# A change to a kernel

A Trainium2 kernel in raw Bass. Each change is traced through the code before it is run; then its result is given, and at the end why.

## The inputs

From the reference program:

~~~python
D_MODEL = 1024
BATCH = 1
SEQ = 512
DEPTH = 2
GRID_W = 64
CTX_LEN = 256
N_Q_HEADS = 8
N_KV_HEADS = 2
GROUP = N_Q_HEADS // N_KV_HEADS
HEAD_DIM = 64
ATTN_WIDTH = N_Q_HEADS * HEAD_DIM
KV_WIDTH = N_KV_HEADS * HEAD_DIM
CONV_WIDTH = D_MODEL - ATTN_WIDTH
IN_WIDTH = ATTN_WIDTH + 2 * KV_WIDTH + 2 * CONV_WIDTH
CONV_KERNEL = 31
CONV_PAD = CONV_KERNEL // 2
WINDOW = 128
BLOCK_Q = 128
SPAN = BLOCK_Q + 2 * WINDOW
D_FF = -(-8 * D_MODEL // (3 * 256)) * 256
ROPE_BASE = 10000.0
ROPE_HALF = HEAD_DIM // 2
ROPE_FREQS = HEAD_DIM // 4
EPS = 1e-6
NEG_INF = -1e30
SCALE = HEAD_DIM ** -0.5
kernel_name = "hybrid_swa_conformer_dit"
_drawn_inputs = setup_inputs
def setup_inputs(seed: int = 0) -> dict:
    key = jax.random.key(seed)
    ks = jax.random.split(key, 20)
    f32 = jnp.float32
    nrm = lambda k, shape, s: jax.random.normal(k, shape, f32) * s
    return {
        "x": nrm(ks[0], (BATCH, SEQ, D_MODEL), 1.0),
        "c": nrm(ks[1], (BATCH, D_MODEL), 1.0),
        "ctx": nrm(ks[2], (BATCH, CTX_LEN, D_MODEL), 1.0),
        "c_ctx": nrm(ks[3], (D_MODEL,), 1.0),
        "w_ada": nrm(ks[4], (DEPTH, D_MODEL, 6 * D_MODEL), D_MODEL ** -0.5),
        "b_ada": nrm(ks[5], (DEPTH, 6 * D_MODEL), 0.02),
        "g_mix": 1.0 + nrm(ks[6], (DEPTH, D_MODEL), 0.05),
        "w_in": nrm(ks[7], (DEPTH, D_MODEL, IN_WIDTH), D_MODEL ** -0.5),
        "attn_sink": nrm(ks[8], (DEPTH, N_Q_HEADS), 1.0),
        "w_dw": nrm(ks[9], (DEPTH, CONV_KERNEL, CONV_WIDTH), CONV_KERNEL ** -0.5),
        "b_dw": nrm(ks[10], (DEPTH, CONV_WIDTH), 0.02),
        "ln_g": 1.0 + nrm(ks[11], (DEPTH, CONV_WIDTH), 0.05),
        "ln_b": nrm(ks[12], (DEPTH, CONV_WIDTH), 0.02),
        "g_attn_out": 1.0 + nrm(ks[13], (DEPTH, ATTN_WIDTH), 0.05),
        "g_conv_out": 1.0 + nrm(ks[14], (DEPTH, CONV_WIDTH), 0.05),
        "w_out": nrm(ks[15], (DEPTH, D_MODEL, D_MODEL), D_MODEL ** -0.5),
        "g_ffn": 1.0 + nrm(ks[16], (DEPTH, D_MODEL), 0.05),
        "w_gate_up": nrm(ks[17], (DEPTH, D_MODEL, 2 * D_FF), D_MODEL ** -0.5),
        "w_down": nrm(ks[18], (DEPTH, D_FF, D_MODEL), D_FF ** -0.5),
        "g_final": 1.0 + nrm(ks[19], (D_MODEL,), 0.05),
    }
def setup_inputs(seed=0):
    import zlib
    import numpy as np
    out = dict(_drawn_inputs(seed))
    spreads = {}
    factors = {'attn_sink': 8.0, 'b_dw': 3.931, 'ln_b': 5.275}
    for name, (base, spread) in spreads.items():
        noise = np.random.default_rng([zlib.crc32(name.encode()), seed]).standard_normal(out[name].shape)
        drawn = base * np.exp(spread * noise) if base else spread * noise
        out[name] = __import__('jax').numpy.asarray(drawn.astype(out[name].dtype))
    for name, factor in factors.items():
        out[name] = (out[name] * factor).astype(out[name].dtype)
    return out
~~~

## The kernel

This version passes the check below. Parts that the changes do not touch are left out, as marked.

~~~python
import math
from contextlib import ExitStack
import numpy as np
import concourse.bass as bass
from concourse import mybir
F32, F32R, BF16 = mybir.dt.float32, mybir.dt.float32r, mybir.dt.bfloat16
ALU, ACT, AX = mybir.AluOpType, mybir.ActivationFunctionType, mybir.AxisListType
P = 128
D = 1024
DT = D // P
DEPTH = 2
N, L = 512, 256
T = N + L
TB, NB, LB = T // P, N // P, L // P
HEADS, KV, HD = 8, 2, 64
GRP = HEADS // KV
AW = HEADS * HD
CW = D - AW
CT = CW // P
TAPS = 31
PAD = TAPS // 2
HC = N + 2
HW = HC + L + 2
D_FF = 2816
FT = D_FF // P
CHUNKS = (8, 8, 6)
GRID_W, FREQS = 64, HD // 4
EPS = 1e-6
SCALE = HD ** -0.5
MASKED = -1e30
MODS = 6
AG = 3
AGW = MODS * D // AG
CC = N + PAD
ZW = PAD + N + PAD + L + PAD + 3
SH = 4
TG = -(-TAPS // SH)
QC = P // SH
RW = CC + L + SH * (TG - 1) + 2
# ... lines 40 to 44 left out
LAYER_COLS = n_
OFF["g_final"], OFF["cond"] = DEPTH * LAYER_COLS, DEPTH * LAYER_COLS + DT
COLS = DEPTH * LAYER_COLS + DT + 2 * DT
PHASES = [("u", 4, 8), ("qkv", 3, 8), ("ob", 2, 8), ("oa", 2, 8)]
for c_, k_ in enumerate(CHUNKS):
    PHASES += [(f"gu{c_}", k_, 8), (f"dn{c_}", 4, k_)]
PAIRS_OF = {name_: pairs_ for name_, pairs_, _ in PHASES}
FIRST, USES = {}, {}
# ... lines 53 to 58 left out
PAIRS = n_
KTILES = [k for _l in range(DEPTH) for _n, pairs, k in PHASES for _p in range(pairs)]
KEY_TILES = [[(0, 1, 4, 5)], [(0, 2, 4), (1, 5)], [(1, 3, 5), (2, 4)], [(2, 3, 4, 5)], [(4, 5)], [(4, 5)]]
MASK_AT = [(1, 1, 2), (0, 0, 2), (0, 0, 2), (0, 0, 1)]
def key_columns(tokens, tiles):
    if tiles == (0, 1, 4, 5):
        return tokens.rearrange("p (a c) -> p a c", c=2 * P)[:, 0:3:2, :]
    step = tiles[1] - tiles[0]
    if step == 1:
        return tokens[:, P * tiles[0]:P * (tiles[-1] + 1)]
    return tokens.rearrange("p (t c) -> p t c", c=P)[:, tiles[0]:tiles[-1] + 1:step, :]
def queries(layer):
    return [(g, b, [t for tiles in KEY_TILES[b] for t in tiles]) for g in range(KV)
            for b in range(TB if layer == 0 else NB)]
class Chain:
    def __init__(self, engine, sem):
        self.engine, self.sem, self.n = engine, sem, 0
    def link(self, instruction):
        instruction.then_inc(self.sem, 1)
        self.n += 1
        self.engine.wait_ge(self.sem, self.n)
def hybrid_backbone(nc, xT, params, w_ada, w_conv, w_mix, w_out, w_gu, w_dn0, w_dn1, w_dn2,
                    rope, ident_in, masks_in, out):
    with ExitStack() as ctx:
        def sb(name, shape, dt=F32):
            return ctx.enter_context(nc.sbuf_tensor(name, shape, dt))
        def sem(name):
            return ctx.enter_context(nc.semaphore(name))
        x = sb("x", [P, DT, T])
        raw = [sb(f"raw{j}", [P, DT, P]) for j in range(2)]
        wH = [sb(f"w_high{j}", [P, DT, P], F32R) for j in range(2)]
        wL = [sb(f"w_low{j}", [P, DT, P], F32R) for j in range(2)]
# ... lines 91 to 93 left out
        with ExitStack() as s:
            ada_sum_ctx = s.enter_context(nc.sbuf_tensor("ada_sum_context", [P, AGW], F32))
# ... lines 96 to 99 left out
        act_out = sb("act_out", [P, T])
# ... lines 101 to 109 left out
        cond = sb("cond", [P, DT, 32])
        cosT = sb("cosT", [P, N])
        sinT = sb("sinT", [P, N])
        ident = sb("ident", [P, P])
# ... lines 114 to 116 left out
        ones = sb("ones", [P, P])
# ... lines 118 to 126 left out
        with ExitStack() as h_scope:
            hH = h_scope.enter_context(nc.sbuf_tensor("h_high", [P, DT, HW], F32R))
            hL = h_scope.enter_context(nc.sbuf_tensor("h_low", [P, DT, HW], F32R))
            with ExitStack() as s:
                z = s.enter_context(nc.sbuf_tensor("z_padded", [P, CT, ZW], F32))
                cv = s.enter_context(nc.sbuf_tensor("conv", [P, CT, T], F32))
                K2 = s.enter_context(nc.sbuf_tensor("k_stacked", [P, KV, 2, T], F32R))
                Q2 = s.enter_context(nc.sbuf_tensor("q_stacked", [P, HEADS, T], F32R))
            with ExitStack() as s:
                conv_high = s.enter_context(nc.sbuf_tensor("conv_high", [P, CT, ZW], F32R))
                conv_low = s.enter_context(nc.sbuf_tensor("conv_low", [P, CT, T], F32R))
                s.enter_context(nc.sbuf_tensor("gap_k_stacked", [P, KV * 2 * T], F32))
                attn_high = s.enter_context(nc.sbuf_tensor("attn_high", [P, CT, T], F32R))
                attn_low = s.enter_context(nc.sbuf_tensor("attn_low", [P, CT, T], F32R))
            with ExitStack() as s:
                s.enter_context(nc.sbuf_tensor("gap_z_conv", [P, CT * (ZW + T)], F32))
                s.enter_context(nc.sbuf_tensor("gap_k", [P, KV * 2 * T + HEADS * T - 2 * SH * RW], F32))
                zr = [s.enter_context(nc.sbuf_tensor(f"z_shifted{j}", [P, SH, RW], F32)) for j in range(2)]
            with ExitStack() as s:
                ada_first = [s.enter_context(nc.sbuf_tensor(f"ada_first{j}", [P, AGW], F32)) for j in range(DT - 1)]
            with ExitStack() as s:
                s.enter_context(nc.sbuf_tensor("gap_conv", [P, CT * (ZW + T)], F32))
                ada_in_u = s.enter_context(nc.sbuf_tensor("ada_in_u", [P, AGW], F32))
            with ExitStack() as s:
                s.enter_context(nc.sbuf_tensor("gap_ff", [P, 2 * max(CHUNKS) * T], F32))
                ada_in_ff = s.enter_context(nc.sbuf_tensor("ada_in_ff", [P, AGW], F32))
            with ExitStack() as s:
                aH = s.enter_context(nc.sbuf_tensor("ff_high", [P, max(CHUNKS), T], F32R))
                aL = s.enter_context(nc.sbuf_tensor("ff_low", [P, max(CHUNKS), T], F32R))
        with ExitStack() as s:
            prob = s.enter_context(nc.sbuf_tensor("prob", [P, 3, 5 * P], F32))
            V = s.enter_context(nc.sbuf_tensor("v_tokens", [P, TB, KV * HD], F32))
            s.enter_context(nc.sbuf_tensor("gap", [P, CT * HW - 5 * P * 3 - TB * KV * HD], F32))
            aT = s.enter_context(nc.sbuf_tensor("attn_out", [P, CT, T], F32))
            s.enter_context(nc.sbuf_tensor("gap2", [P, CT * (HW - T)], F32))
            PT = s.enter_context(nc.sbuf_tensor("probT", [P, 2, 5, GRP, P], F32))
        bank = ctx.enter_context(nc.psum_tensor("banks", [P, 8, 512], F32))
        wide = bank[:].rearrange("p b n -> p (b n)")
        ADA, SMALL, BC, PTB = 4, 5, 6, 4
        probs = [prob[:, 0, :], prob[:, 1, :], prob[:, 2, :], act_out[:, 0:5 * P]]
        def score_place(u, keys):
            at = 1024 * (u % 2) + (P if len(keys) == 5 else 0)
            return wide[:, at:at + P * len(keys)]
        par_in, x_in, const_in, mask_in = sem("par_in"), sem("x_in"), sem("const_in"), sem("mask_in")
        raw_in = [sem(f"raw_in{j}") for j in range(2)]
        ada_in = [sem(f"ada_in{j}") for j in range(2)]
        first_in = [sem(f"ada_first_in{j}") for j in range(DT)]
        wd_in = [sem(f"w_conv_in{j}") for j in range(2)]
        zr_in = [sem(f"z_shifted_in{j}") for j in range(2)]
        y_out = sem("out_stored")
        w_high, w_low = sem("w_high_ready"), sem("w_low_ready")
        gemm = sem("gemm_tile_done")
        slot_free = [sem(f"slot_read_out{j}") for j in range(2)]
        consts, cond_ok, casts_ok, nsink_ok = sem("constants_set"), sem("cond_ready"), sem("casts_ready"), sem("neg_sink_ready")
        ada_mm, ada_rowed = sem("ada_unit_done"), sem("ada_rows_copied")
        ada_read = sem("ada_tile_added")
        ada_tr, ada_cols = sem("ada_rows_transposed"), sem("ada_columns_ready")
        sum_ok, tok_mm, tok_root = sem("feature_sum_ready"), sem("token_mean_done"), sem("token_root_done")
        diag_ok, bc_ok = sem("diagonal_ready"), sem("stat_broadcast_done")
# ... lines 186 to 203 left out
        def col(name, i, layer=0):
            o = (layer * LAYER_COLS if name not in ("g_final", "cond") else 0) + OFF[name] + i
            return par[:, o:o + 1]
        def streams(context):
            return [(0, N, 0)] + ([(N, T, 1)] if context else [])
        def hcols(a, b):
            return slice(a, b) if a < N else slice(a + HC - N, b + HC - N)
        def mod_cols(context):
            return [(0, 0, N), (1, HC, HW)] if context else [(0, 0, N // 2), (1, N // 2, HC)]
        def tok_cols(context, of_h):
            return [(0, 0, N)] + ([(1, *((HC, HC + L) if of_h else (N, T)))] if context else [])
        def product(slot, context):
            if context:
                return wide[:, 1024 * slot:1024 * slot + T], lambda ap: ap[:, 0:T]
            return bank[:, 2 * slot:2 * slot + 2, 0:N // 2], lambda ap: ap[:, 0:N].rearrange("p (h n) -> p h n", h=2)
        def gains(layer, which, context, k):
            return [(a, b, gain[:, layer, which, k, v:v + 1]) for a, b, v in streams(context)]
        def shift_cols(slot):
            return bank[:, 2 * slot + 1, L:L + 2]
        STATS = [(l, s) for l in range(DEPTH) for s in ("n1", "mean", "var", "cn", "an", "n2")] + [(DEPTH, "n1")]
# ... lines 224 to 240 left out
        ADA_IN = {(0, "u"): 1, (0, "qkv"): 2, (0, "gu0"): 3, (0, "gu1"): 4, (0, "dn1"): 5}
        ON_PE = ("u", "qkv")
        SUM_IN, TURN_IN = {(0, "dn0"): 3, (0, "dn1"): 4, (0, "gu2"): 5}, {(0, "qkv"): 1}
        def units_before(unit):
            return DT * (unit[0] - 3) + unit[1]
        def gates_before(layer, where):
            return layer * (CT + FT) + (CT if where == "gu" else 0)
        def ada_units(layer, name, block):
            if (layer, name) not in ADA_IN:
                return []
            blocks = 2 * PAIRS_OF[name]
            at = (0, 1, 1, 2, 3, 3, 4, 5) if name == "qkv" else [blocks // DT * k for k in range(DT)]
            return [(ADA_IN[layer, name], k) for k in range(DT) if at[k] == block]
# ... lines 254 to 264 left out
        CONV_AFTER = {("u", 6): 1, ("u", 7): 2, ("qkv", 0): 3}
        block = ctx.enter_context(nc.Block())
        @block.sync
        def _(sp):
            sp.dma_start(par[:], params).then_inc(par_in, 16)
            def load_ada(unit):
                tile, landed, _, free = ADA_PLACES[unit]
                if free:
                    sp.wait_ge(*free)
                if unit == (ADA_IN[0, "qkv"], 1):
                    sp.wait_ge(conv_mm, CT - 1)
                sp.dma_start(tile, w_ada[unit[0], unit[1]]).then_inc(landed, 16)
            for k in range(DT):
                sp.dma_start(x[:, k, :], xT[k]).then_inc(x_in, 16)
                load_ada((0, k))
                if k == 3:
                    sp.dma_start(ident[:], ident_in).then_inc(const_in, 16)
                    sp.dma_start(act_out[:, 0:2 * P], masks_in).then_inc(mask_in, 16)
            for j in range(2):
                sp.dma_start(raw[j][:].rearrange("p k m -> p (k m)"), w_mix[0, j, 0]).then_inc(raw_in[j], 16)
            sp.dma_start(cosT[:], rope[0]).then_inc(const_in, 16)
            sp.dma_start(sinT[:], rope[1]).then_inc(const_in, 16)
            for layer in range(DEPTH):
                for name, pairs, ktiles in PHASES:
                    base = FIRST[layer, name]
                    src, skip = {"u": (w_mix, 0), "qkv": (w_mix, 4), "oa": (w_out, 0), "ob": (w_out, 2),
                                 "gu0": (w_gu, 0), "gu1": (w_gu, CHUNKS[0]), "gu2": (w_gu, CHUNKS[0] + CHUNKS[1]),
                                 "dn0": (w_dn0, 0), "dn1": (w_dn1, 0), "dn2": (w_dn2, 0)}[name]
                    def load_block(i, j):
                        sp.dma_start(raw[j][:, 0:ktiles, :],
                                     src[layer, j, i + skip].rearrange("p (k m) -> p k m", m=P)).then_inc(raw_in[j], 16)
                    if (layer, name) in ADA_IN:
                        late = []
                        for i in range(pairs):
                            for j in range(2):
                                if base + i > 0:
                                    sp.wait_ge(w_low, 2 * (base + i) + j - 1)
                                    load_block(i, j)
                                for u in late:
# ... lines 304 to 307 left out
                    else:
                        with sp.Fori(0, pairs) as i:
                            for j in range(2):
                                sp.wait_ge(w_low, i * 2 + (2 * base + j - 1))
                                load_block(i, j)
            for k in range(DT):
                sp.wait_ge(y_ok, k + 1)
                sp.dma_start(out[k], x[:, k, 0:N]).then_inc(y_out, 16)
            sp.wait_ge(y_out, 16 * DT)
        @block.tensor
        def _(pe):
            mm = nc.tensor.matmul
            def ada_unit(unit):
                k = unit[1]
                tile, landed, count, _ = ADA_PLACES[unit]
                pe.wait_ge(landed, count)
                for q in range(4):
                    last = mm(bank[32 * q:32 * q + 32, ADA, :], cond[:, k, :], tile[:, 512 * q:512 * q + 512],
                              start=(k == 0), stop=(k == DT - 1), tile_position=(0, 32 * q))
                last.then_inc(ada_mm, 1)
            def ada_sum(g):
                pe.wait_ge(ada_read, DT * (g - 2))
                for v in range(2):
                    for q in range(4):
                        last = mm(bank[32 * q:32 * q + 32, ADA, :], pick[:, v, :], ada_sums[v][:, 512 * q:512 * q + 512],
                                  start=(v == 0), stop=(v == 1), tile_position=(0, 32 * q))
                last.then_inc(ada_mm, 1)
            def ada_turn(g):
                pe.wait_ge(ada_rowed, g + 1)
                for j in range(4):
                    last = nc.tensor.transpose(bank[:, SMALL, P * j:P * j + P], ada_row[g][:, P * j:P * j + P], ident[:])
                last.then_inc(ada_tr, 1)
            def sum_ready(key):
                if key[1] in ("mean", "var", "cn"):
                    pe.wait_ge(conv_sum, conv_sum_index[key] + 1)
                else:
                    pe.wait_ge(sum_ok, sum_index[key] + 1)
            def stat_tokens(key, blocks):
                sum_ready(key)
                width = mean_col[:, 0:1] if key[1] in ("n1", "n2") else mean_col[:, 1:2]
                for b in range(blocks):
                    last = mm(bank[:, SMALL, b:b + 1], ssum[:, P * b:P * b + P], width, start=True, stop=True)
                last.then_inc(tok_mm, 1)
            def stat_broadcast(key, blocks):
                if key[1] == "mean":
                    sum_ready(key)
                    pe.wait_ge(conv_ok, (CT - 1) * (key[0] + 1))
                    lat, con = ssum[:, 0:N], ssum[:, N:T]
                else:
                    pe.wait_ge(diag_ok, root_index[key] + 1)
                    if key[1] == "cn":
                        pe.wait_ge(a_ok, group_index[key[0], len(queries(key[0])) - 1] + 1)
                    if key[1] == "an":
                        pe.wait_ge(rs_ok, rs_index[key[0], "cn"] + 1)
                    lat, con = scratch[:, 0:N], scratch[:, N:T]
                last = mm(bank[:, BC, 0:N], ones[:], lat, start=True, stop=True)
                if blocks > NB:
                    last = mm(bank[:, BC + 1, 0:L], ones[:], con, start=True, stop=True)
                last.then_inc(bc_ok, 1)
# ... lines 367 to 380 left out
            def gemm_block(layer, name, i, j, ktiles, rhsH, rhsL, cols, ready=None, after=()):
                pe.wait_ge(w_low, i * 2 + (2 * FIRST[layer, name] + j + 1))
                if not isinstance(i, int) or USES[layer, name] + i > 0:
                    pe.wait_ge(slot_free[j], i + USES[layer, name])
                tile_product(j, 0, j, ktiles, rhsH, rhsL, 0, cols, ready, after)
            def conv_tile(layer, k):
# ... lines 387 to 390 left out
                if k == 1:
                    pe.wait_ge(rs_ok, rs_index[layer, "n1"] + 1)
                else:
                    pe.wait_ge(conv_ok, (CT - 1) * layer + k - 1)
# ... lines 395 to 400 left out
                last.then_inc(conv_mm, 1)
            def phase(layer, name, ktiles, rhsH, rhsL, cols, ready=None, key=None, blocks=TB):
                pairs = PAIRS_OF[name]
                with_ada = (layer, name) in ADA_IN and name in ON_PE
# ... lines 405 to 428 left out
            def out_phase(layer, name, blocks):
                high, low = (conv_high, conv_low) if name == "ob" else (attn_high, attn_low)
                for t in range(DT):
                    i, j, m = t // 4, t // 2 % 2, t % 2
                    if m == 0:
                        pe.wait_ge(w_low, 2 * (FIRST[layer, name] + i) + j + 1)
                    if t >= 2 or name == "oa":
                        pe.wait_ge(slot_free[m], USES[layer, name] + t // 2)
# ... lines 437 to 476 left out
                def turn(n):
                    u, keys = unit0 + n, qs[order[n][0]][2]
                    pe.wait_ge(prob_ok, u + 1)
                    if n:
                        pe.wait_ge(pt_ok, u)
                    else:
                        pe.wait_ge(v_ready, layer + 1)
                    for m in range(len(keys)):
                        last = nc.tensor.transpose(wide[:, 512 * PTB + P * m:512 * PTB + P * m + P],
                                                   probs[u % 4][:, P * m:P * m + P], ident[:])
                    last.then_inc(pt_ps, 1)
                def values(q, m):
                    g, b, keys = qs[q]
                    n = group_index[layer, q]
                    if m == 0:
                        pe.wait_ge(pt_ok, GRP * (n + 1))
                        if q == 0:
                            pe.wait_ge(rs_ok, rs_index[layer, "var"] + 1)
                        if n >= 2:
                            pe.wait_ge(a_ok, n - 1)
                    for odd in range(2):
                        last = mm(bank[HD * odd:HD * odd + HD, BC + n % 2, 0:2 * P], V[:, keys[m], HD * g:HD * g + HD],
                                  PT[:, n % 2, m, 2 * odd:2 * odd + 2, :].rearrange("p h q -> p (h q)"),
                                  start=(m == 0), stop=(m == len(keys) - 1), tile_position=(0, HD * odd))
                    if m == len(keys) - 1:
                        last.then_inc(pv_ok, 1)
# ... lines 503 to 516 left out
                    if n >= GRP:
                        q = n // GRP - 1
                        for m in range(len(qs[q][2])):
                            if m * GRP // len(qs[q][2]) == n % GRP:
                                values(q, m)
                for m in range(len(qs[-1][2])):
                    values(len(qs) - 1, m)
            pe.wait_ge(consts, 5)
            pe.wait_ge(cond_ok, 1)
            for k in range(DT - 1):
                ada_unit((0, k))
            stat_tokens((0, "n1"), TB)
            ada_unit((0, DT - 1))
            pe.wait_ge(const_in, 48)
            stat_broadcast((0, "n1"), TB)
            ada_turn(0)
            for layer in range(DEPTH):
                context = layer == 0
                blocks = TB if context else NB
                pe.wait_ge(sh_ok, 2 * layer + 1)
                phase(layer, "u", DT, hH, hL, mod_cols(context), (h_ok, h_index[layer, "n1"]),
                      (layer, "n1") if layer else None, TB)
                for i in range(PAIRS_OF["qkv"]):
                    for j in range(2):
                        turn = i + j == 0 and (layer, "qkv") in TURN_IN
                        keys_or_values = 2 * i + j in (0, 5)
# ... lines 543 to 566 left out
        def _(act):
            f = nc.scalar.activation
            def split_high(layer, name, i, j):
                step = 4 if name in ("oa", "ob") else 2
                done = 2 * USES[layer, name] + (2 * j + 2 if step == 4 else j + 1)
                act.wait_ge(gemm, i * step + done)
                act.wait_ge(raw_in[j], i * 16 + 16 * (FIRST[layer, name] + 2))
                k = ktiles_after(layer, name, i)
                f(wH[j][:, 0:k, :], raw[j][:, 0:k, :], ACT.Copy).then_inc(w_high, 1)
            def first_high():
                for j in range(2):
                    act.wait_ge(raw_in[j], 16)
                    f(wH[j][:], raw[j][:], ACT.Copy).then_inc(w_high, 1)
            def square(series, layer, k, src):
                n = sq_index[layer, series] + k
                if n >= 2:
                    act.wait_ge(sq_used, n - 1)
                w = src.shape[-1]
                f(sq[n % 2][:, 0:w], src, ACT.Square).then_inc(sq_ok, 1)
            def root(key, blocks):
                act.wait_ge(tok_mm, root_index[key] + 1)
                f(per_tok[:, 0, 0:blocks], bank[:, SMALL, 0:blocks], ACT.Sqrt, bias=eps[:]).then_inc(tok_root, 1)
            def copy_root(key, width):
                act.wait_ge(bc_ok, stat_index[key] + 1)
                f(rs[:, 0:width], wide[:, 512 * BC:512 * BC + width], ACT.Copy).then_inc(rs_ok, 1)
            def high(k, src, scales):
                for a, b, scale in scales:
                    last = f(hH[:, k, hcols(a, b)], src[:, a:b], ACT.Copy, scale=scale)
                last.then_inc(high_ok, 1)
            def shift_high(layer, shift):
                for at in (N, HW - 2):
                    last = f(hH[:, :, at:at + 2], mod[:, layer, shift * DT:(shift + 1) * DT, :], ACT.Copy)
                last.then_inc(sh_high, 1)
            def ada_rows(g):
                act.wait_ge(ada_mm, DT * min(g + 1, 3) + max(g - 2, 0))
                if g == 1:
                    act.wait_ge(z_ok, CT)
                f(ada_row[g], bank[:, ADA, :], ACT.Copy).then_inc(ada_rowed, 1)
            def ada_after(layer, name):
                if (layer, name) in ADA_IN and name in ON_PE:
                    ada_rows(ADA_IN[layer, name])
            def conv_copy(layer, k, width):
                act.wait_ge(conv_mm, (CT - 1) * layer + k)
                f(cv[:, k, 0:width], wide[:, 512 * BC:512 * BC + width], ACT.Identity, bias=col("b_dw", k, layer))\
                    .then_inc(conv_ok, 1)
            def conv_norm(layer, n, width):
# ... lines 613 to 624 left out
                elif n in (12, 13, 14, 15):
                    k = n - 12
                    f(conv_high[:, k, 0:width], cv[:, k, 0:width], ACT.Copy, scale=col("g_conv", k, layer)).then_inc(conv_hi, 1)
            def attention(layer, width):
                qs = queries(layer)
                order = [(q, i) for q in range(len(qs)) for i in range(GRP)]
                unit0 = GRP * group_index[layer, 0]
                def exponential(n):
                    u, (q, i) = unit0 + n, order[n]
                    w, c = P * len(qs[q][2]), u % 4
                    act.wait_ge(max_ok, u + 1)
                    if u >= 4:
                        act.wait_ge(pt_ps, u - 3)
                    f(probs[u % 4][:, 0:w], score_place(u, qs[q][2]), ACT.Exp,
                      bias=nmax[:, c:c + 1], scale=SCALE, accum_out=psums[:, c:c + 1])
                    f(esink[:, c:c + 1], col("sink", qs[q][0] * GRP + i, layer), ACT.Exp,
                      bias=nmax[:, c:c + 1]).then_inc(exp_ok, 1)
                def prob_turned(n):
                    u, (q, i) = unit0 + n, order[n]
                    group = group_index[layer, q]
                    if n >= 2 * GRP:
                        act.wait_ge(pv_ok, group - 1)
                    w = len(qs[q][2])
                    act.wait_ge(pt_ps, u + 1)
                    f(PT[:, group % 2, 0:w, i % 2 * 2 + i // 2, :],
                      wide[:, 512 * PTB:512 * PTB + P * w].rearrange("p (k q) -> p k q", k=w), ACT.Copy).then_inc(pt_ok, 1)
                act.wait_ge(v_tr, layer + 1)
                f(V[:], wide[:, 512 * PTB:512 * PTB + T].rearrange("p (t c) -> p t c", t=TB), ACT.Copy).then_inc(v_ready, 1)
                for n in range(-3, len(order)):
                    if n >= 0:
                        prob_turned(n)
                    if n + 3 < len(order):
                        exponential(n + 3)
                    if n >= 0:
                        conv_norm(layer, n, width)
            act.wait_ge(par_in, 16)
            act.wait_ge(consts, 5)
            f(cond[:, :, 0:2], par[:, OFF["cond"]:OFF["cond"] + 2 * DT].rearrange("p (k v) -> p k v", v=2),
              ACT.Silu).then_inc(cond_ok, 1)
            act.wait_ge(x_in, 16 * DT)
            for k in range(DT):
                square("x", 0, k, x[:, k, :])
            act.wait_ge(const_in, 48)
            f(identb[:], ident[:], ACT.Copy)
            act.wait_ge(mask_in, 16)
            f(maskb[:].rearrange("p m t -> p (m t)"), act_out[:, 0:2 * P], ACT.Copy).then_inc(casts_ok, 1)
            act.wait_ge(casts_ok, 1)
            root((0, "n1"), TB)
            ada_rows(0)
            first_high()
            copy_root((0, "n1"), T)
            act.wait_ge(ada_cols, 1)
            shift_high(0, 0)
            for k in range(DT):
                high(k, x[:, k, :], gains(0, 0, True, k))
            for layer in range(DEPTH):
                context = layer == 0
                width, blocks = (T, TB) if context else (N, NB)
                if layer:
                    root((layer, "n1"), TB)
                    copy_root((layer, "n1"), T)
                for i in range(PAIRS_OF["u"]):
                    split_high(layer, "u", i, 0)
                    if i == 3:
                        conv_copy(layer, 1, width)
# ... lines 690 to 698 left out
                for i in range(3):
                    for j in range(2):
                        split_high(layer, "qkv", i, j)
                        t = 2 * i + j
                        if 0 < t < 5:
                            act.wait_ge(r_ok, 5 * layer + t + 1)
                            f(Q2[0:HD, 2 * t - 2, 0:width], tmp[j][0:HD, 0:width], ACT.Copy)
                            f(Q2[HD:P, 2 * t - 1, 0:width], tmp[j][HD:P, 0:width], ACT.Copy).then_inc(qk_high, 1)
                        elif t == 0:
                            act.wait_ge(r_ok, 5 * layer + t + 1)
# ... lines 709 to 731 left out
                for t in range(DT):
# ... lines 733 to 736 left out
                    if t == 5:
                        for k in range(CT):
                            act.wait_ge(an_ok, CT * layer + k + 1)
                            f(attn_high[:, k, 0:width], aT[:, k, 0:width], ACT.Copy).then_inc(high_ok, 1)
                for t in range(DT):
                    if t % 2:
# ... lines 743 to 751 left out
                for c, tiles in enumerate(CHUNKS):
                    gu, dn = f"gu{c}", f"dn{c}"
                    ff = layer * FT + sum(CHUNKS[:c])
                    def gu_pair(i, first=False):
                        split_high(layer, gu, i, 0)
                        act.wait_ge(slot_free[0], i + (USES[layer, gu] + 1))
                        for a, b, v in streams(context):
                            last = f(act_out[:, a:b], tmp[0][:, a:b], ACT.Silu, bias=shifted[:, 0, v:v + 1])
                        last.then_inc(gate_ok, 1)
                        if first and (layer, gu) in SUM_IN:
                            ada_rows(SUM_IN[layer, gu])
                        split_high(layer, gu, i, 1)
                        act.wait_ge(ff_ok, i + (ff + 1))
                        f(aH[:, i, 0:width], tmp[1][:, 0:width], ACT.Copy).then_inc(ff_high, 1)
                    gu_pair(0, first=True)
                    with act.Fori(1, tiles - 1) as i:
                        gu_pair(i)
                    gu_pair(tiles - 1)
                    def dn_pair(i, more=True, first=False):
                        for j in range(2):
                            if more:
# ... lines 773 to 799 left out
        def _(dve):
            chain = Chain(dve, dve_self)
            tt, stt, ts = nc.vector.tensor_tensor, nc.vector.scalar_tensor_tensor, nc.vector.tensor_scalar
            def f32(ap):
                return ap.bitcast(F32)
            def split_low(layer, name, i, j):
                dve.wait_ge(w_high, i * 2 + (2 * FIRST[layer, name] + j + 3))
                k = ktiles_after(layer, name, i)
                tt(wL[j][:, 0:k, :], raw[j][:, 0:k, :], f32(wH[j][:, 0:k, :]), ALU.subtract).then_inc(w_low, 1)
            def add_square(series, layer, k, width):
                n = sq_index[layer, series] + k
                dve.wait_ge(sq_ok, n + 1)
                if k:
                    dve.wait_ge(sq_used, n)
                    tt(ssum[:, 0:width], ssum[:, 0:width], sq[n % 2][:, 0:width], ALU.add).then_inc(sq_used, 1)
                else:
                    nc.vector.tensor_copy(ssum[:, 0:width], sq[n % 2][:, 0:width]).then_inc(sq_used, 1)
            def sum_done(series, layer, tiles):
                dve.wait_ge(sq_used, sq_index[layer, series] + tiles)
                nc.vector.tensor_copy(mx[:, 0:1], ssum[:, 0:1]).then_inc(sum_ok, 1)
            def diagonal(key, blocks):
                n = root_index[key] + 1
                dve.wait_ge(tok_root, n)
                chain.link(nc.vector.reciprocal(per_tok[:, 1, 0:blocks], per_tok[:, 0, 0:blocks]))
                for b in range(blocks):
                    last = ts(diag[:, b, :], ident[:], per_tok[:, 1, b:b + 1], None, ALU.mult)
                last.then_inc(diag_ok, 1)
            def low(n, k, src, scales):
                dve.wait_ge(high_ok, n + 1)
                for a, b, scale in scales:
                    last = stt(out=hL[:, k, hcols(a, b)], in0=src[:, a:b], scalar=scale,
                               in1=f32(hH[:, k, hcols(a, b)]), op0=ALU.mult, op1=ALU.subtract)
                last.then_inc(h_ok, 1)
            def shift_low(layer, shift):
                dve.wait_ge(sh_high, 2 * layer + (1 if shift == 0 else 2))
                for at in (N, HW - 2):
                    last = tt(hL[:, :, at:at + 2], mod[:, layer, shift * DT:(shift + 1) * DT, :],
                              f32(hH[:, :, at:at + 2]), ALU.subtract)
                last.then_inc(sh_ok, 1)
            def scale_product(slot, context):
                src, like = product(slot, context)
                nc.vector.tensor_copy(shifted[:, slot, :], shift_cols(slot))
                tt(like(tmp[slot]), src, like(rs), ALU.mult).then_inc(slot_free[slot], 1)
            def ada_columns(g):
                layer, gg = g // AG, g % AG
                dve.wait_ge(ada_tr, g + 1)
                for v in range(2):
                    src = bank[:, SMALL, :].rearrange("p (j q z) -> p q j z", q=4, z=32)[:, :, :, v]
                    dst = mod[:, layer, 16 * gg:16 * gg + 16, v].rearrange("p (q j) -> p q j", q=4)
                    o = layer * LAYER_COLS + OFF["b_ada"] + 16 * gg
                    last = tt(dst, src, par[:, o:o + 16].rearrange("p (q j) -> p q j", q=4), ALU.add)
                chain.link(last)
                if gg != 1:
                    which = gg // 2
                    vec = 1 if gg == 0 else 4
                    o = layer * LAYER_COLS + OFF["g_mix" if which == 0 else "g_ffn"]
                    for v in range(2):
                        last = stt(out=gain[:, layer, which, :, v], in0=mod[:, layer, vec * DT:(vec + 1) * DT, v],
                                   scalar=1.0, in1=par[:, o:o + DT], op0=ALU.add, op1=ALU.mult)
                    chain.link(last)
                nc.vector.tensor_copy(mx[:, 1:2], mod[:, layer, 16 * gg, 0:1]).then_inc(ada_cols, 1)
            def ada_after(layer, name):
                if (layer, name) in ADA_IN:
                    ada_columns(ADA_IN[layer, name])
# ... lines 864 to 878 left out
            def update(layer, slot, use, gate, t, context):
                dve.wait_ge(slot_free[slot], use)
                for a, b, v in streams(context):
                    xt = x[:, t, a:b]
                    last = stt(out=xt, in0=bank[:, 2 * slot + (a >= N), 0:b - a],
                               scalar=mod[:, layer, bass.ds(t + gate * DT, 1), v], in1=xt, op0=ALU.mult, op1=ALU.add)
                last.then_inc(slot_free[slot], 1)
            def gate_out(layer, name, t, context):
                n = DT * layer + t
                dve.wait_ge(gemm, 2 * USES[layer, name] + t + 1)
                if n >= 2:
                    dve.wait_ge(x_added, n - 1)
                for a, b, v in streams(context):
                    last = stt(out=tmp[t % 2][:, a:b], in0=bank[:, 2 * (t % 2) + (a >= N), 0:b - a],
                               scalar=mod[:, layer, 2 * DT + t, v:v + 1], in1=rs[:, a:b], op0=ALU.mult, op1=ALU.mult)
                last.then_inc(slot_free[t % 2], 1)
            def attention(layer, width):
# ... lines 896 to 898 left out
                def row_max(n):
                    u, (q, _) = unit0 + n, order[n]
                    c = u % 4
                    dve.wait_ge(s_ok, u + 1)
                    nc.vector.reduce_max(mx[:, c:c + 1], score_place(u, qs[q][2]), AX.X).then_inc(row_ok, 1)
                def neg_max(n):
                    u, (q, i) = unit0 + n, order[n]
                    c, h = u % 4, qs[q][0] * GRP + i
                    dve.wait_ge(row_ok, u + 1)
                    ts(nmax[:, c:c + 1], mx[:, c:c + 1], -SCALE, nsink[:, layer, h:h + 1], ALU.mult, ALU.min)\
                        .then_inc(max_ok, 1)
                def add_sink(n):
                    u, c = unit0 + n, (unit0 + n) % 4
                    dve.wait_ge(exp_ok, u + 1)
                    tt(psums[:, c:c + 1], psums[:, c:c + 1], esink[:, c:c + 1], ALU.add).then_inc(sink_ok, 1)
                def invert(n):
                    u, c = unit0 + n, (unit0 + n) % 4
                    dve.wait_ge(sink_ok, u + 1)
                    nc.vector.reciprocal(psums[:, c:c + 1], psums[:, c:c + 1]).then_inc(recip_ok, 1)
                def divide(n):
                    u, w = unit0 + n, P * len(qs[order[n][0]][2])
                    dve.wait_ge(recip_ok, u + 1)
                    ts(probs[u % 4][:, 0:w], probs[u % 4][:, 0:w], psums[:, u % 4:u % 4 + 1], None, ALU.mult)\
                        .then_inc(prob_ok, 1)
                def group_out(q):
                    (g, b, _), n = qs[q], group_index[layer, q]
                    dve.wait_ge(pv_ok, n + 1)
                    nc.vector.tensor_copy(aT[:, 2 * g:2 * g + 2, P * b:P * b + P],
                                          bank[:, BC + n % 2, 0:2 * P].rearrange("p (h q) -> p h q", h=2)).then_inc(a_ok, 1)
                row_max(0)
                neg_max(0)
                for n in range(-3, len(order)):
# ... lines 931 to 940 left out
                    if n in (16, 17, 18, 19):
                        k = n - 16
                        dve.wait_ge(conv_hi, CT * layer + k + 1)
                        stt(out=conv_low[:, k, 0:width], in0=cv[:, k, 0:width], scalar=col("g_conv", k, layer),
                            in1=f32(conv_high[:, k, 0:width]), op0=ALU.mult, op1=ALU.subtract).then_inc(conv_lo, 1)
                    if n % GRP == 0 and n >= 2 * GRP:
                        group_out(n // GRP - 2)
                group_out(len(qs) - 2)
                group_out(len(qs) - 1)
            def rope(layer, t, j, context, split):
                turned = [(m + FREQS) % 32 for m in range(32)]
                r, rot = tmp[j], scratch
# ... lines 953 to 963 left out
                chain.link(stt(out=r[:, 0:N], in0=r[:, 0:N], scalar=shifted[:, j, 0:1], in1=cosT[:], op0=ALU.add,
                               op1=ALU.mult))
                tt(r[:, 0:N], r[:, 0:N], rot[:, 0:N], ALU.add).then_inc(r_ok, 1)
            dve.wait_ge(par_in, 16)
            for layer in range(DEPTH):
                o = layer * LAYER_COLS + OFF["sink"]
                ts(nsink[:, layer, :], par[:, o:o + HEADS], -1.0, None, ALU.mult).then_inc(nsink_ok, 1)
            for k in range(DT):
                add_square("x", 0, k, T)
            sum_done("x", 0, DT)
            dve.wait_ge(const_in, 48)
            dve.wait_ge(nsink_ok, DEPTH)
            diagonal((0, "n1"), TB)
            for j in range(2):
                dve.wait_ge(w_high, j + 1)
                tt(wL[j][:], raw[j][:], f32(wH[j][:]), ALU.subtract).then_inc(w_low, 1)
            ada_columns(0)
            shift_low(0, 0)
            for k in range(DT):
                low(k, k, x[:, k, :], gains(0, 0, True, k))
            for layer in range(DEPTH):
                context = layer == 0
                width, blocks = (T, TB) if context else (N, NB)
                if layer:
                    diagonal((layer, "n1"), TB)
                dve.wait_ge(rs_ok, rs_index[layer, "n1"] + 1)
                def taps(first, last):
                    if first == 0:
                        dve.wait_ge(zpad, layer + 1)
                    for j in range(first, last):
# ... lines 994 to 1026 left out
                for i in range(3):
                    for j in range(2):
                        t = 2 * i + j
                        if 0 < t < 5:
# ... lines 1031 to 1034 left out
                            tt(Q2[0:HD, 2 * t - 1, 0:width], tmp[j][HD:P, 0:width], f32(Q2[HD:P, 2 * t - 1, 0:width]),
                               ALU.subtract).then_inc(qk_ok, 1)
                        elif t == 0:
                            rope(layer, t, j, True, True)
# ... lines 1039 to 1067 left out
                for t in range(DT):
# ... lines 1069 to 1073 left out
                    if t == 4:
                        dve.wait_ge(bc_ok, stat_index[layer, "an"] + 1)
                        for k in range(CT):
                            stt(out=aT[:, k, 0:width], in0=aT[:, k, 0:width], scalar=col("g_attn", k, layer),
                                in1=wide[:, 512 * BC:512 * BC + width], op0=ALU.mult, op1=ALU.mult).then_inc(an_ok, 1)
                    if t == 6:
                        for k in range(CT):
                            dve.wait_ge(high_ok, h_index[layer, "an"] + k + 1)
                            tt(attn_low[:, k, 0:width], aT[:, k, 0:width], f32(attn_high[:, k, 0:width]),
                               ALU.subtract).then_inc(h_ok, 1)
                n = h_index[layer, "n2"]
                for t in range(DT):
# ... lines 1086 to 1100 left out
                for c, tiles in enumerate(CHUNKS):
                    gu, dn = f"gu{c}", f"dn{c}"
                    ff = layer * FT + sum(CHUNKS[:c])
                    def gu_pair(i):
# ... lines 1105 to 1119 left out
                        dve.wait_ge(ff_high, i + (ff + 1))
                        tt(aL[:, i, 0:width], tmp[1][:, 0:width], f32(aH[:, i, 0:width]), ALU.subtract).then_inc(ff_low, 1)
                        dve.wait_ge(ff_low, i + (ff + 1))
                    apart = tiles - 1 if (layer, gu) in ADA_IN else 1
# ... lines 1124 to 1130 left out
                    gu_pair(tiles - 1)
                    def dn_pair(i, more=True):
                        for j in range(2):
                            t = i * 2 + j
# ... lines 1135 to 1141 left out
                            if c == 2:
                                if layer + 1 < DEPTH:
                                    dve.wait_ge(high_ok, t + (h_index[layer + 1, "n1"] + 1))
                                    for a, b, v in streams(True):
                                        last = stt(out=hL[:, t, hcols(a, b)], in0=x[:, t, a:b],
# ... lines 1147 to 1151 left out
                                dve.wait_ge(sq_used, i * 2 + (n + j))
                                tt(ssum[:, 0:width], ssum[:, 0:width], sq[j][:, 0:width], ALU.add).then_inc(sq_used, 1)
                    if c == 2:
                        if layer + 1 < DEPTH:
# ... lines 1156 to 1168 left out
            diagonal((DEPTH, "n1"), NB)
            dve.wait_ge(bc_ok, stat_index[DEPTH, "n1"] + 1)
            for k in range(DT):
                stt(out=x[:, k, 0:N], in0=x[:, k, 0:N], scalar=col("g_final", k), in1=wide[:, 512 * BC:512 * BC + N],
# ... lines 1173 to 1185 left out
            def load_conv(layer, k):
                pool.dma_start(wD[:, k % 2].rearrange("p g m -> p (g m)"), w_conv[layer, k]).then_inc(wd_in[k % 2], 16)
# ... lines 1188 to 1227 left out
                def sum_squares(series):
                    n = sq_index[layer, series]
                    pool.wait_ge(sq_ok, n + 2)
                    nc.gpsimd.tensor_tensor(ssum[:, 0:w], sq[n % 2][:, 0:w], sq[(n + 1) % 2][:, 0:w], ALU.add)\
                        .then_inc(sq_used, 2)
                    for k in (2, 3):
                        pool.wait_ge(sq_ok, n + k + 1)
                        pool.wait_ge(sq_used, n + k)
                        nc.gpsimd.tensor_tensor(ssum[:, 0:w], ssum[:, 0:w], sq[(n + k) % 2][:, 0:w], ALU.add)\
                            .then_inc(sq_used, 1)
                    pool.wait_ge(sq_used, n + 4)
                    nc.gpsimd.tensor_copy(sum_mark[:], ssum[:, 0:1]).then_inc(conv_sum, 1)
# ... lines 1240 to 1249 left out
def ktiles_after(layer, name, i):
    p = FIRST[layer, name] + (i if isinstance(i, int) else 0) + 1
    return KTILES[min(p, PAIRS - 1)] if isinstance(i, int) else KTILES[FIRST[layer, name]]
def weight_blocks(w, outs, k_tiles):
    blocks = np.stack([np.concatenate([w[:, P * k:P * k + P, o:o + P] for k in ks], axis=2)
                       for o, ks in zip(outs, k_tiles)], axis=1)
    layers, n = blocks.shape[:2]
    return np.ascontiguousarray(blocks.reshape(layers, n // 2, 2, P, -1).transpose(0, 2, 1, 3, 4))
def conv_blocks(w):
    taps = np.zeros((DEPTH, TG * SH, CW), np.float32)
    taps[:, 0:TAPS, :] = w
    taps = taps.reshape(DEPTH, TG, SH, CT, SH, QC)
    out = np.zeros((DEPTH, CT, SH, QC, TG, SH, QC), np.float32)
    c = np.arange(QC)
    out[:, :, :, c, :, :, c] = taps.transpose(5, 0, 3, 2, 1, 4)
    return out.reshape(DEPTH, CT, P, TG * P)
# ... lines 1266 to 1274 left out
    rope = np.stack([np.cos(ang), sign * np.sin(ang)]).astype(np.float32)
    q, k = np.arange(P)[:, None], np.arange(P)[None, :]
    masks = np.concatenate([np.where(k >= q, 0.0, MASKED), np.where(k <= q, 0.0, MASKED)], axis=1).astype(np.float32)
    return rope, np.eye(P, dtype=np.float32), masks
def kernel(**inputs):
# ... lines 1280 to 1282 left out
    def cols(v):
        return v.reshape(-1, P).T
# ... lines 1285 to 1294 left out
    w_mix = weight_blocks(a["w_in"], mix, [range(DT)] * len(mix))
# ... lines 1296 to 1305 left out
    rope, ident, masks = host_constants()
# ... lines 1307 to 1312 left out
    args = {n: nc.dram_tensor(f"in_{n}", v.shape, mybir.dt.from_np(v.dtype), kind="ExternalInput").ap()
            for n, v in arrays.items()}
    out = nc.dram_tensor("out_yT", (DT, P, N), F32, kind="ExternalOutput").ap()
# ... lines 1316 to 1320 left out
~~~

## The check

Each version is built for the chip and then run in the instruction-level simulator with its race detector on. The run must end, and the outputs must be finite and agree with the reference within bounds. A version can fail by a data race, a semaphore race, a deadlock, NaN or inf, wrong values, a read of memory that it has not written, or a refusal by the build. The simulator fills memory that was never written with NaN and refuses most reads of bytes that still belong to an earlier tile. The race detector takes semaphore waits and drains, with what follows from them, as order. Queue order serves between TensorE's matmuls and transposes, except in the row-tile case below; on another engine it does not order a compute instruction's write after an earlier compute instruction's read, whatever the distance. It also counts as data races, when nothing orders them, two engines on one PSUM bank and 32-partition quadrant, reads included; two matmuls from different row tiles of one tiling mode into one bank and quadrant; and two Pool instructions in which different Q7 cores both read or both write the same 16 partitions, the cores being counted from each operand's start partition. A wait on an engine's compute instruction covers its earlier compute instructions. Most reads of SBUF or PSUM bytes last written under another tensor's name are refused, padding included.

## Change 1, to the kernel above

~~~diff
--- before.py
+++ after.py
@@ -167,13 +167,14 @@
         def score_place(u, keys):
             at = 1024 * (u % 2) + (P if len(keys) == 5 else 0)
             return wide[:, at:at + P * len(keys)]
-        par_in, x_in, const_in, mask_in = sem("par_in"), sem("x_in"), sem("const_in"), sem("mask_in")
+        par_in, const_in, mask_in = sem("par_in"), sem("const_in"), sem("mask_in")
+        x_in = [sem(f"x_in{k}") for k in range(DT)]
         raw_in = [sem(f"raw_in{j}") for j in range(2)]
         ada_in = [sem(f"ada_in{j}") for j in range(2)]
         first_in = [sem(f"ada_first_in{j}") for j in range(DT)]
         wd_in = [sem(f"w_conv_in{j}") for j in range(2)]
         zr_in = [sem(f"z_shifted_in{j}") for j in range(2)]
-        y_out = sem("out_stored")
+        rope_in, y_out = sem("rope_in"), sem("out_stored")
         w_high, w_low = sem("w_high_ready"), sem("w_low_ready")
         gemm = sem("gemm_tile_done")
         slot_free = [sem(f"slot_read_out{j}") for j in range(2)]
@@ -274,16 +275,19 @@
                 if unit == (ADA_IN[0, "qkv"], 1):
                     sp.wait_ge(conv_mm, CT - 1)
                 sp.dma_start(tile, w_ada[unit[0], unit[1]]).then_inc(landed, 16)
+            def load_first(j):
+                sp.dma_start(raw[j][:].rearrange("p k m -> p (k m)"), w_mix[0, j, 0]).then_inc(raw_in[j], 16)
             for k in range(DT):
-                sp.dma_start(x[:, k, :], xT[k]).then_inc(x_in, 16)
+                sp.dma_start(x[:, k, :], xT[k]).then_inc(x_in[k], 16)
+            sp.dma_start(ident[:], ident_in).then_inc(const_in, 16)
+            sp.dma_start(act_out[:, 0:2 * P], masks_in).then_inc(mask_in, 16)
+            for k in range(DT):
                 load_ada((0, k))
-                if k == 3:
-                    sp.dma_start(ident[:], ident_in).then_inc(const_in, 16)
-                    sp.dma_start(act_out[:, 0:2 * P], masks_in).then_inc(mask_in, 16)
-            for j in range(2):
-                sp.dma_start(raw[j][:].rearrange("p k m -> p (k m)"), w_mix[0, j, 0]).then_inc(raw_in[j], 16)
-            sp.dma_start(cosT[:], rope[0]).then_inc(const_in, 16)
-            sp.dma_start(sinT[:], rope[1]).then_inc(const_in, 16)
+                if k == DT - 3:
+                    load_first(0)
+            load_first(1)
+            sp.dma_start(cosT[:], rope[0]).then_inc(rope_in, 16)
+            sp.dma_start(sinT[:], rope[1]).then_inc(rope_in, 16)
             for layer in range(DEPTH):
                 for name, pairs, ktiles in PHASES:
                     base = FIRST[layer, name]
@@ -523,13 +527,20 @@
                     values(len(qs) - 1, m)
             pe.wait_ge(consts, 5)
             pe.wait_ge(cond_ok, 1)
-            for k in range(DT - 1):
+            def keep_busy(n):
+                for _ in range(n):
+                    mm(bank[:, BC + 1, L:2 * L], ones[:], cond[:].rearrange("p k v -> p (k v)"), start=True, stop=True)
+            for k in range(DT):
                 ada_unit((0, k))
-            stat_tokens((0, "n1"), TB)
-            ada_unit((0, DT - 1))
-            pe.wait_ge(const_in, 48)
-            stat_broadcast((0, "n1"), TB)
+                if k == 2:
+                    stat_tokens((0, "n1"), TB)
+                elif k == 4:
+                    stat_broadcast((0, "n1"), TB)
+                else:
+                    keep_busy(3)
+            pe.wait_ge(const_in, 16)
             ada_turn(0)
+            keep_busy(9)
             for layer in range(DEPTH):
                 context = layer == 0
                 blocks = TB if context else NB
@@ -573,10 +584,9 @@
                 act.wait_ge(raw_in[j], i * 16 + 16 * (FIRST[layer, name] + 2))
                 k = ktiles_after(layer, name, i)
                 f(wH[j][:, 0:k, :], raw[j][:, 0:k, :], ACT.Copy).then_inc(w_high, 1)
-            def first_high():
-                for j in range(2):
-                    act.wait_ge(raw_in[j], 16)
-                    f(wH[j][:], raw[j][:], ACT.Copy).then_inc(w_high, 1)
+            def first_high(j):
+                act.wait_ge(raw_in[j], 16)
+                f(wH[j][:], raw[j][:], ACT.Copy).then_inc(w_high, 1)
             def square(series, layer, k, src):
                 n = sq_index[layer, series] + k
                 if n >= 2:
@@ -661,22 +671,23 @@
             act.wait_ge(consts, 5)
             f(cond[:, :, 0:2], par[:, OFF["cond"]:OFF["cond"] + 2 * DT].rearrange("p (k v) -> p k v", v=2),
               ACT.Silu).then_inc(cond_ok, 1)
-            act.wait_ge(x_in, 16 * DT)
             for k in range(DT):
+                act.wait_ge(x_in[k], 16)
                 square("x", 0, k, x[:, k, :])
-            act.wait_ge(const_in, 48)
+            act.wait_ge(const_in, 16)
             f(identb[:], ident[:], ACT.Copy)
             act.wait_ge(mask_in, 16)
             f(maskb[:].rearrange("p m t -> p (m t)"), act_out[:, 0:2 * P], ACT.Copy).then_inc(casts_ok, 1)
             act.wait_ge(casts_ok, 1)
             root((0, "n1"), TB)
+            copy_root((0, "n1"), T)
+            first_high(0)
             ada_rows(0)
-            first_high()
-            copy_root((0, "n1"), T)
             act.wait_ge(ada_cols, 1)
             shift_high(0, 0)
             for k in range(DT):
                 high(k, x[:, k, :], gains(0, 0, True, k))
+            first_high(1)
             for layer in range(DEPTH):
                 context = layer == 0
                 width, blocks = (T, TB) if context else (N, NB)
@@ -971,16 +982,19 @@
             for k in range(DT):
                 add_square("x", 0, k, T)
             sum_done("x", 0, DT)
-            dve.wait_ge(const_in, 48)
+            def first_low(j):
+                dve.wait_ge(w_high, j + 1)
+                tt(wL[j][:], raw[j][:], f32(wH[j][:]), ALU.subtract).then_inc(w_low, 1)
+            dve.wait_ge(const_in, 16)
             dve.wait_ge(nsink_ok, DEPTH)
             diagonal((0, "n1"), TB)
-            for j in range(2):
-                dve.wait_ge(w_high, j + 1)
-                tt(wL[j][:], raw[j][:], f32(wH[j][:]), ALU.subtract).then_inc(w_low, 1)
+            first_low(0)
             ada_columns(0)
             shift_low(0, 0)
             for k in range(DT):
                 low(k, k, x[:, k, :], gains(0, 0, True, k))
+            first_low(1)
+            dve.wait_ge(rope_in, 32)
             for layer in range(DEPTH):
                 context = layer == 0
                 width, blocks = (T, TB) if context else (N, NB)
~~~

### Trace

1. The hunks, in order.
- `x_in` becomes eight semaphores; `rope_in` is new.
- SP: all `x` tiles first, then `ident` (`const_in`), the masks, and `load_ada((0, k))`. `load_first(0)` follows k = 5 and `load_first(1)` follows the loop. `cosT` and `sinT` move to `rope_in`.
- PE: the new `keep_busy` writes `bank[:, BC + 1, L:2 * L]` (bank 7) from `ones` and `cond`. `stat_tokens` (bank 5) follows unit 2 and `stat_broadcast` (banks 6, 7) follows unit 4. The `const_in` wait becomes 16 and moves before `ada_turn(0)`; `keep_busy(9)` follows the turn.
- ACT: `first_high(j)` is split, `x_in[k]` is waited per tile, and `const_in` at 16. The order is `root`, `copy_root`, `first_high(0)`, `ada_rows(0)`, the `high` loop, `first_high(1)`.
- DVE: `first_low(j)` is split the same way, `const_in` at 16, and a new `rope_in` wait at 32.

2. DMA counts. Each `x_in[k]` has one DMA of 16 and one wait at 16, so only the full landing meets it. `const_in` now carries `ident` alone, and all three waits read 16. `rope_in` collects 16 + 16, and the wait at 32 needs both. The printed reader of `cosT` and `sinT` is DVE `rope`, inside the layer loop, after `dve.wait_ge(rope_in, 32)`. The middle of `rope` is left out. Eight more semaphores are small against the 256 on the core, of which some are reserved.

3. DVE reads of `x`. Does `low(k, k, x[:, k, :], ...)` see landed data without a wait of its own? It waits `high_ok >= k + 1`, which ACT raises after passing all eight `x_in[k]` waits. That chain covers it.

4. Is the `keep_busy` operand legal? The moving operand is `cond` flattened, 8 × 32 = 256 fp32 columns, and the stationary one is `ones`, [128, 128] fp32. The output is columns 256 to 511 of bank 7, 256 wide and inside one bank. Are all 32 columns of `cond` written? `Silu` writes `[:, :, 0:2]`; the writer of the rest is left out. `ada_unit` already reads `cond[:, k, :]` whole for k = 0 to 7, so the set of bytes read is unchanged. The reads follow `consts >= 5` and `cond_ok >= 1`. `ones` is read earlier than before, behind the same `consts` wait; its writer is left out too.

5. Do the filler matmuls disturb the open group in bank 4 (`ADA`)? The Trainium skill, "PSUM — Partial Sum Buffer", says a first matmul clears written-bits only in the bank holding its output. `keep_busy` clears bank 7 alone. The broadcast into `bank[:, 7, 0:L]` is a single `start=True` matmul, and later clears leave its data in place. Values in banks 4, 6 and 7 stay right as far as flags go.

6. PE order by hand.
- k = 0, 1: unit, then `keep_busy(3)`.
- k = 2: unit, then `stat_tokens`, which waits `sum_ok >= 1` and raises `tok_mm` to 1.
- k = 3: unit, then `keep_busy(3)`.
- k = 4: unit, then `stat_broadcast`, which waits `diag_ok >= 1`, writes bank 6 columns 0 to 511 and bank 7 columns 0 to 255 (`blocks` 6 > `NB` 4), and raises `bc_ok` to 1.
- k = 5, 6, 7: each unit waits only for its DMA, then `keep_busy(3)` writes bank 7 on all 128 partitions.

Nine filler matmuls thus follow the `bc_ok` increment, the first with only `pe.wait_ge(landed, count)` for unit 5 in front of it.

7. Who else touches bank 7 then? `copy_root((0, "n1"), T)` waits `bc_ok >= 1` and reads `wide[:, 512 * BC:512 * BC + width]`. That is columns 3072 to 3839: all of bank 6 and columns 0 to 255 of bank 7, on all four quadrants. It then raises `rs_ok`.

8. Does anything order that ACT read against the fillers of k = 5 to 7?
- Read before write would need PE to wait on `rs_ok` or a later ACT increment, directly or through another engine that has waited for it. Between the broadcast and those fillers PE waits only on `landed`. Those DMAs are issued by SP in the prologue behind `if free: sp.wait_ge(*free)`, and `ADA_PLACES` is left out. Group 0 has eight `first_in` semaphores and seven `ada_first` tiles, and no printed line ties these loads to `rs_ok`.
- Write before read would need ACT to wait on an increment after the fillers. `copy_root` waits `bc_ok`, which precedes them. The wait `ada_mm >= 8` sits in `ada_rows(0)`, which now comes after `copy_root`.

The columns differ (256 to 511 against 0 to 255), but the same skill page states that a different address in one bank and quadrant still collides. The check counts two engines on one bank and quadrant as a race. This pair is unordered on every schedule.

9. `keep_busy(9)` after `ada_turn(0)`. `ada_turn` waits `ada_rowed >= 1`, raised by `ada_rows(0)`, which ACT issues after `copy_root`. A wait on an engine's compute instruction covers its earlier compute instructions, so these nine are ordered after the read. The fillers of k = 0, 1 and 3 precede `bc_ok` on the PE queue and are covered by it. Only k = 5, 6 and 7 are exposed.

10. Bank 5. `root` reads it after `tok_mm >= 1`. `ada_turn` overwrites it after `ada_rowed >= 1`, which covers `root`. In bank 4, `ada_rows(0)` reads after `ada_mm >= 8`, and the fillers after unit 7 write bank 7, a different bank.

11. The removed wait before `stat_broadcast`. Its operands are `ones` and `scratch`. `diag_ok` comes from DVE after its own `const_in >= 16` wait. PE's first use of `ident` is `ada_turn`, behind the new wait, so no cover is lost.

12. Deadlock in the prologue?
- ACT squares need DVE `add_square`, whose `sq_used` lets `sum_done` give `sum_ok`, then PE `tok_mm`, ACT `tok_root`, DVE `diag_ok`, PE `bc_ok`, ACT `copy_root`.
- `first_high(0)` needs `raw_in[0]`, loaded after unit 5's DMA, and takes `w_high` to 1. `first_low(0)` takes `w_low` to 1.
- `ada_rows(0)`, `ada_turn(0)` and `ada_columns(0)` give `ada_cols` = 1. Then come `shift_high`, `shift_low`, and `high`/`low` for k = 0 to 7.
- `first_high(1)` and `first_low(1)` take both counters to 2 without waiting on any GEMM.

PE's first block waits `w_low >= 1` and its second `w_low >= 2`, and both are reachable. SP's next load of `raw[0]` waits `w_low >= 2 * 1 + 0 - 1 = 1`, after both readers of `raw[0]`. The order of increments, j = 0 then j = 1, matches the old numbering. The printed lines hold no cycle.

13. Weighing. The semaphore changes close with exact counts, the operands are legal, and no space grows. The fault found is the TensorE write to bank 7 by `keep_busy(3)` at k = 5, 6 and 7 against ScalarE's `copy_root` read of that bank. It lies in the prologue, ahead of any layer work, and no printed wait orders it on any schedule. The forecast is a data race reported as a PSUM bank conflict on bank 7. The fillers only keep the array warm and the rest aims at a correct result, so this is no stub.

Verdict before the run: it fails with a data race (chance of passing: 4 in 100).

### Result

The version failed with a data race.

~~~text
PsumBankConflict: PSUM bank conflict (core 0): Activation READ(banks) and the earlier PE WRITE(banks) both use PSUM bank 7, partitions 0-31, and nothing orders them: the earlier instruction is PE instruction #44 and engine Activation is only synchronized with PE instructions through #37.
Prior Instruction I-739 :  PE Matmult out=[dt.float32@banks_set+3840:[[4096, 128], [1, 256]]] in=[dt.float32@cond_set:[[256, 128], [1, 256]], dt.float32@ones_set:[[128, 128], [1, 128]]] start_tensor_calc=True stop_tensor_calc=True tile_size=(128, 128) tile_position=(0, 0) 
Current Instruction I-6738 : ACT Activation wait:S[stat_broadcast_done]>=1 out=[dt.float32@inv_root_set:[[768, 128], [1, 768]]] in=[dt.float32@banks_set+3072:[[4096, 128], [1, 768]], 0, 1, 0] func=ActivationFunctionType.Copy  update:S[inv_root_ready]++1
~~~

## Trying a fix

Steps 6 to 8 found this fault. PE #44 is a `keep_busy` write at 3840, bank 7 column 256; ACT reads 3072 to 3839 behind only `stat_broadcast_done` at 1, covering PE through #37. The fillers need a bank no other engine reads then.

~~~diff
--- before.py
+++ after.py
@@ -530,5 +530,5 @@
             def keep_busy(n):
                 for _ in range(n):
-                    mm(bank[:, BC + 1, L:2 * L], ones[:], cond[:].rearrange("p k v -> p (k v)"), start=True, stop=True)
+                    mm(bank[:, 3, L:2 * L], ones[:], cond[:].rearrange("p k v -> p (k v)"), start=True, stop=True)
             for k in range(DT):
                 ada_unit((0, k))
~~~

The printed prologue code of ACT and DVE touches only banks 4 to 7, so bank 3 has one user until a GEMM product is read behind a later PE increment. All fillers stay. The new risk is written-bits left in bank 3, which the product's first matmul likely clears; `tile_product` is left out. ACT now writes `rs` and `wH[0]` before waiting for unit 7, and overlap with a left-out tile could still show. Passing is likely. Chance of passing: 84 in 100.

The patched version passed the check.

The run confirms that no other engine meets the fillers in bank 3 without an order; it was not run on a chip. The patch cures the fault: the shared bank is gone, every filler stays, and no wait or overlap is given up. The forecast's doubts about `tile_product` and about tiles under `rs` and `wH[0]` rested on left-out lines, and the run showed no fault there. No other printed place needs mending.

## Why change 1 failed

The deciding rule is the check's: two engines on one bank and quadrant race, whatever the columns, unless something orders the two accesses. The Trainium skill, "PSUM — Partial Sum Buffer", agrees: overlap raises `PSUM_COLLISION` and readers mostly get wrong data, so a chip would be harmed whenever the two overlap in time (not run). The earlier kernel had no filler, and after the broadcast the prologue's matmuls wrote only bank 5.

The trace in hindsight. Step 8 decided it, and it holds: neither direction had a wait, and disjoint columns give no cover. It rested partly on the left-out `ADA_PLACES`; the result settles that unit 5's load wait does not order PE behind `copy_root`. Step 4 rested on left-out writers of `cond` and `ones`; the patched version keeps both operands and the same waits, which settles that doubt in the simulator. Steps 2 and 12 leaned on left-out parts of `rope` and `load_ada`'s `free` waits; those lines stand unchanged in the patched version. The trace named no second fault, and the runs showed none.

To carry over. When warm-up matmuls are added or a PSUM read is moved, list every access, read or write, that another engine makes to the filler's bank and quadrant, and find for each the wait that orders it before or after the filler. Unused columns of a bank in use are not a free target.
